# A change to a kernel

A Trainium2 kernel in raw Bass. Each change is traced through the code before it is run; then its result is given, and at the end why.

## The inputs

From the reference program:

~~~python
D_MODEL = 1024
BATCH = 1
SEQ = 256
DEPTH = 2
DEC_BATCH = 8
DEC_SEQ = 4
PAST_LEN = 2048
PAGE_SIZE = 128
D_MIX = D_MODEL
D_A = D_MIX // 4
D_B = D_MIX // 4
D_C = D_MIX // 4
D_D = D_MIX - D_A - D_B - D_C
CONV_A_W = 31
CONV_C_W = 3
CHUNK = 128
N_HEADS_B = 4
HD_B = D_B // N_HEADS_B
POOL_WINDOWS = (2, 4, 8, 16)
N_POOL_GROUPS = 4
POOL_GC = D_D // N_POOL_GROUPS
POOL_PAST = 15
D_IN = 2 * D_A + 2 * D_B + 3 * D_C + D_D
SPLIT_POINTS = (D_A, 2 * D_A, 2 * D_A + D_B, 2 * D_A + 2 * D_B, 2 * D_A + 2 * D_B + D_C,
                2 * D_A + 2 * D_B + 2 * D_C, 2 * D_A + 2 * D_B + 3 * D_C)
D_FF = (7 * D_MODEL) // 2
N_EXPERTS = 8
TOP_K = 2
MOE_BLOCK = 128
N_DENSE = (DEPTH + 1) // 2
N_MOE = DEPTH // 2
ALPHA = (2.0 * DEPTH) ** 0.25
BETA = (8.0 * DEPTH) ** -0.25
LN_EPS = 1e-5
kernel_name = "hymba_conv_gmlp_pool_deepnorm_decode"
~~~

The reference program's inputs, by name, type and shape:

~~~text
x_prompt: float32 [1, 256, 1024]
x_sample: float32 [8, 4, 1024]
state_conv_a: float32 [2, 8, 30, 256]
state_conv_c: float32 [2, 8, 2, 256]
state_pool_d: float32 [2, 8, 15, 256]
ln_in_g: float32 [1024]
ln_in_b: float32 [1024]
w_in: float32 [2, 1024, 2048]
conv_a_w: float32 [2, 31, 256]
conv_a_b: float32 [2, 256]
ln_a_g: float32 [2, 256]
ln_a_b: float32 [2, 256]
ln_v_g: float32 [2, 256]
ln_v_b: float32 [2, 256]
w_s: float32 [2, 4, 128, 128]
b_s: float32 [2, 4, 128]
conv_c_w: float32 [2, 3, 256]
w_pool: float32 [2, 4, 64, 64]
pool_scale: float32 [2, 256]
w_out: float32 [2, 1024, 1024]
ln_mix_g: float32 [2, 1024]
ln_mix_b: float32 [2, 1024]
w_ff_gate: float32 [1, 1024, 3584]
w_ff_up: float32 [1, 1024, 3584]
w_ff_down: float32 [1, 3584, 1024]
w_router: float32 [1, 1024, 8]
w_e_gate: float32 [1, 8, 1024, 3584]
w_e_up: float32 [1, 8, 1024, 3584]
w_e_down: float32 [1, 8, 3584, 1024]
ln_ffn_g: float32 [2, 1024]
ln_ffn_b: float32 [2, 1024]
~~~

## The kernel

This version passes the check below. Parts that the changes do not touch are left out, as marked.

~~~python
from contextlib import ExitStack
import numpy as np
import concourse.bass as bass
from concourse import mybir
ALU = mybir.AluOpType
ACT = mybir.ActivationFunctionType
AX_X = mybir.AxisListType.X
F32 = mybir.dt.float32
F32R = mybir.dt.float32r
I32 = mybir.dt.int32
U32 = mybir.dt.uint32
P = 128
DEPTH, D_MODEL, SEQ, DEC_BATCH, DEC_SEQ = 2, 1024, 256, 8, 4
N_SAMPLE = DEC_BATCH * DEC_SEQ
TOKENS = SEQ + N_SAMPLE
KB = D_MODEL // P
# ... lines 17 to 20 left out
D_FF, N_EXPERTS = 3584, 8
# ... lines 22 to 24 left out
TT = 3
TC = TOKENS + 2
XW = 304
TILE_ROWS = [P, P, TOKENS - 2 * P]
SLOTS = 6
SPLIT = 3
FPC = 2
CH = KB * FPC * P
GROUPS = FB // FPC
GC = 512
# ... lines 35 to 40 stand in the diff
LEVELS = (TOKENS - 1) // W
CAND = LEVELS * N_EXPERTS
N_ITEMS = N_EXPERTS + MAX_EXTRA + 1
PAIRS = N_EXPERTS // 2
# ... lines 45 to 56 left out
Z_BLOCKS = [2, 3, 0, 1, 6, 7, 4, 5, 14, 15, 12, 13, 8, 9, 10, 11]
# ... lines 58 to 68 left out
    at = 2 * KB + layer * VEC_LAYER
# ... lines 70 to 75 left out
    at = 0
# ... lines 77 to 81 left out
def build(nc, t_in, t_out):
    ctx = ExitStack()
    with ctx:
        def sb(name, shape, dt=F32):
            return ctx.enter_context(nc.sbuf_tensor(name, shape, dt))
        def sem(name):
            return ctx.enter_context(nc.semaphore(name))
# ... lines 89 to 100 left out
        ext_at = (nc.sbuf_base + 31) // 32 * 32
# ... lines 102 to 104 left out
        assert ext_at + 2 * 4 * KB * W <= nc.sbuf_base
        work_at = (nc.sbuf_base + 31) // 32 * 32
        work = sb("work", [P, FB * TOKENS])
        assert nc.sbuf_base == work_at + 4 * FB * TOKENS
# ... lines 109 to 111 left out
        odd_at = nc.sbuf_base + (P - nc.sbuf_base) % 512
        ws_t = sb("ws_t", [P, DEPTH, HEADS, CHUNK])
        ws_s = sb("ws_s", [N_SAMPLE, DEPTH, HEADS, N_SAMPLE])
# ... lines 115 to 122 stand in the diff
        w_router = sb("w_router", [P, KB, N_EXPERTS])
        rstd_at = (nc.sbuf_base + 31) // 32 * 32
        rstd_bc = sb("rstd_bc", [P, TC])
        assert nc.sbuf_base == rstd_at + 4 * TC
        scat = nc.alloc_sbuf_tensor_at("scat0", [P, TOKENS], F32R, offset=rstd_at)
        var_tok = sb("var_tok", [P, TT])
        rstd_tok = sb("rstd_tok", [P, TT])
        minus_half = sb("minus_half", [P, TT])
# ... lines 131 to 137 stand in the diff
            v = buf[:, at:at + n]
            if len(dims) == 2:
# ... lines 140 to 143 left out
        at = 0
        acc_a_w, at = part(work, at, MB, TC)
        sig_w, at = part(work, at, MB, TC)
        gv_w, at = part(work, at, MB, TC)
        gu_w, at = part(work, at, MB, TC)
        cc_w, at = part(work, at, MB, TC)
        acc_a, sig, gv, gu, cc = (v[:, :, 0:TOKENS] for v in (acc_a_w, sig_w, gv_w, gu_w, cc_w))
        vn, at = part(work, at, MB, TOKENS)
        sq_s, at = part(work, at, MB, TOKENS)
        acc_c, at = part(work, at, MB, LEN_C)
        sum_a, at = part(work, at, MB, LEN_D)
        sum_b, at = part(work, at, MB, LEN_D)
        v_tok, at = part(work, at, TT, MB * P)
# ... lines 157 to 176 left out
        at = 0
        gate_e, at = part(work, at, 2, GC)
        sel_w, _ = part(bs[:, :, :, :].rearrange("p l b t -> p (l b t)"), 0, TT, W)
        def over_work(name, shape):
# ... lines 181 to 183 left out
            assert at <= FB * TOKENS
            return t
        h_tok_hi = over_work("h_tok_hi", [P, TT, D_MODEL])
        h_tok_lo = over_work("h_tok_lo", [P, TT, D_MODEL])
        sel = over_work("sel", [P, TT, 2 * W])
        at = 0
        def slots_of(x):
            flat = x[:, :, :].rearrange("p k t -> p (k t)")
            return flat[:, 0:2 * KB * W].rearrange("p (e k n) -> p e k n", e=2, k=KB)
        xs_hi, xs_lo = slots_of(x_hi), slots_of(x_lo)
# ... lines 194 to 199 stand in the diff
        a_hi = [v[:, 0:GB * W].rearrange("p (f n) -> p f n", f=GB) for v in (ad_hi, odd_hi)]
        a_lo = [v[:, 0:GB * W].rearrange("p (f n) -> p f n", f=GB) for v in (ad_lo, odd_lo)]
# ... lines 202 to 205 left out
        slot_gate, at = part(ybuf, at, 2)
        item_pos, at = part(ybuf, at, TT, N_ITEMS)
        item_gate, at = part(ybuf, at, TT, N_ITEMS)
        logit, at = part(ybuf, at, TT, N_EXPERTS)
        logit_t, at = part(ybuf, at, TOKENS)
        key, at = part(ybuf, at, TT, N_EXPERTS)
        hot1, at = part(ybuf, at, TT, N_EXPERTS)
        hot2, at = part(ybuf, at, TT, N_EXPERTS)
        chosen, at = part(ybuf, at, TT, N_EXPERTS)
        cand_pos, at = part(ybuf, at, TT, CAND)
        cand_gate, at = part(ybuf, at, TT, CAND)
        col, at = part(ybuf, at, 8, TT)
        counts, at = part(ybuf, at, N_EXPERTS)
        is_extra, at = part(ybuf, at, CAND)
        extra_rank, at = part(ybuf, at, CAND)
        picked, at = part(ybuf, at, MAX_EXTRA, CAND)
        tmp, at = part(ybuf, at, max(MAX_EXTRA, CAND) * CAND)
        tab_f, at = part(ybuf, at, 1 + MAX_EXTRA)
        assert at <= KB * TOKENS
        def const(name, dims=None):
            a, n = cst_at(name)
            v = cst[:, a:a + n]
            return v.rearrange("p (a b) -> p a b", a=dims) if dims else v
        ident = const("ident")
        before = const("before")
# ... lines 231 to 257 left out
        logits_ready, logits_out, logits_turned = sem("logits_ready"), sem("logits_out"), sem("logits_turned")
        h_turned, h_tok_hi_done, h_tok_lo_done = sem("h_turned"), sem("h_tok_hi_done"), sem("h_tok_lo_done")
# ... lines 260 to 265 stand in the diff
        table_ready, chosen_top = sem("table_ready"), sem("chosen_top")
        chunk_done = sem("chunk_done")
# ... lines 268 to 271 left out
        sel_ready, sel_w_ready, gathered = sem("sel_ready"), sem("sel_w_ready"), sem("gathered")
        x_hi_done, x_lo_done = sem("x_hi_done"), sem("x_lo_done")
        sel_turned, scat_ready = sem("sel_turned"), sem("scat_ready")
        e_silu, e_act, a_turned = sem("e_silu"), sem("e_act"), sem("a_turned")
        a_hi_done, a_lo_done = sem("a_hi_done"), sem("a_lo_done")
        y_lo_done, y_hi_done, scattered, added = (sem("y_lo_done"), sem("y_hi_done"), sem("scattered"),
                                            sem("added"))
# ... lines 279 to 288 left out
        for layer in range(DEPTH):
            for j, c in enumerate(Z_CHUNKS):
                stream.append((t_in["w_in"][layer, 0, c], z_ready, 16 * layer + FPC * (j + 1)))
            for j, c in enumerate(OUT_CHUNKS):
                whole.append(len(stream))
                done = (w_out_done, 3 * layer + j + 1) if j < 3 else (proj_ready, KB * (proj_uses + 1))
                stream.append((t_in["w_out"][layer, c, 0], *done))
            proj_uses += 1
            if layer == 0:
# ... lines 298 to 300 left out
                for g in range(GROUPS):
                    done = (down_chunk, FPC * (g + 1)) if g < GROUPS - 1 else (proj_ready, 8 * proj_uses + 8)
# ... lines 303 to 339 left out
        def _(sp):
# ... lines 341 to 370 left out
            n_items = sp.value_load(table[0:1, 0:1], min_val=N_EXPERTS, max_val=N_EXPERTS + MAX_EXTRA)
# ... lines 372 to 376 left out
            y_out = t_out["y_t"].rearrange("(k p) t -> p k t", p=P)
            for q in range(4):
                sp.wait_ge(ln_out, OUT_AT["ffn1"] + 2 * (q + 1))
                sp.dma_start(y_out[:, 2 * q:2 * q + 2, :], h[:, 2 * q:2 * q + 2, :]).then_inc(st_y, 16)
            sp.wait_ge(st_y, 64)
        @block.tensor
        def _(pe):
# ... lines 384 to 431 left out
            def w_parts(out, c, at, hi, lo, first, last):
                slot = cut_no(c) % SPLIT
# ... lines 434 to 437 left out
            def z_first_chunk(c0, i, norm=None):
                c = c0 + i
                slot = cut_no(c) % SPLIT
# ... lines 441 to 482 left out
            def z_block(layer, n, c0):
                if layer == 0 and n == 4:
                    c = c0 + n // FPC
                    slot, at = cut_no(c) % SPLIT, Z_BLOCKS[n] % FPC * P
# ... lines 487 to 593 left out
            def dense(c0, norm):
                first = [(which, f) for which in range(2) for f in range(FPC)]
                pe.wait_ge(lo_done, cut_no(c0) + 2)
                pe.wait_ge(bias_lo, DEFERRED.index("mix0") + 1)
                for k in range(KB):
# ... lines 599 to 601 left out
                    for which, f in first:
                        last = w_parts(bank[2 * f + which][:, 0:TC], c0 + which, k * FPC * P + f * P,
                                       x_hi[:, k, 0:TC], x_lo[:, k, 0:TC], k == 0, k == KB - 1)
                        if k == KB - 1:
                            last.then_inc(up_ready if which else gate_ready, 1)
# ... lines 607 to 691 left out
            def gather_pair(p, q, first=False):
# ... lines 693 to 701 left out
                last.then_inc(gathered, 1)
# ... lines 703 to 710 left out
            def turn_pair(p, q):
                pe.wait_ge(x_rows_in, 32 * p)
# ... lines 713 to 716 left out
                last.then_inc(gathered, 1)
            def gather_one(n, half):
                pe.wait_ge(sel_ready, PAIRS + n - N_EXPERTS + 1)
# ... lines 720 to 725 left out
                last.then_inc(gathered, 1)
            def parts(out, hi, lo, w_at, columns, first, last):
                slot = (CUT0 + w_at) % SPLIT
                for n, (x, w) in enumerate(((hi, w_hi), (hi, w_lo), (lo, w_hi))):
                    ins = mm(out, x, w[slot][:, columns], start=(first and n == 0), stop=(last and n == 2),
# ... lines 731 to 736 left out
            for q in range(4):
                if q >= 2:
# ... lines 739 to 750 stand in the diff
                        pe.wait_ge(lo_done, i * CPI + CUT0 + p + 1)
                        for k in range(KB // 2):
                            kk = half * (KB // 2) + k
                            last = parts(out, xs_hi[:, e, kk, :], xs_lo[:, e, kk, :], p, slice(k * GC, (k + 1) * GC),
                                         kk == 0, kk == KB - 1)
                        last.then_inc(chunk_done, 1)
                def turn(g):
                    pe.wait_ge(e_act, i * E_GROUPS + g + 1)
                    for f in range(GB):
                        last = nc.tensor.transpose(bank[6][:, f * W:(f + 1) * W], gate_e[:, g % 2, f * P:(f + 1) * P],
                                                   ident)
                    last.then_inc(a_turned, 1)
                def down(g, half):
# ... lines 764 to 766 left out
                    for f in range(GB // 2):
                        ff = half * (GB // 2) + f
                        for d in range(2):
                            at = f * D_MODEL + d * 512
                            last = parts(bank[4 + d][:, :], a_hi[g % 2][:, ff, :], a_lo[g % 2][:, ff, :], p,
# ... lines 772 to 784 stand in the diff
                        pe.wait_ge(e_act, i * E_GROUPS + g - 1)
# ... lines 786 to 791 stand in the diff
                    if g == E_GROUPS - 1:
                        turn(g)
                    down(g - 1, 1)
                if after == "pair":
                    turn_pair(x_next, 0)
                    turn_pair(x_next, 1)
                if after == "one":
                    gather_one(i + 1, 0)
                down(E_GROUPS - 1, 0)
                if after == "pair":
                    for q in (2, 3):
# ... lines 803 to 826 stand in the diff
                    out = bank[SCATTER_BANKS[d]][:, 0:TOKENS]
                    for q in of:
                        mm(out, y_hi[q][:, d, :], scat[q][:, :], start=(q == of[0]), stop=False)
# ... lines 830 to 842 stand in the diff
        def _(act):
            A = nc.scalar.activation
# ... lines 845 to 847 left out
            def ln_squares(name, x, sq):
                for b in range(LN_BLOCKS[name]):
                    act.wait_ge(ln_xc, LN_AT[name] + b + 1)
                    A(sq[:, b, :], x[:, b, :], ACT.Square).then_inc(ln_sq, 1)
# ... lines 852 to 865 left out
            def cut(c):
# ... lines 867 to 874 left out
                A(w_hi[n % SPLIT][:, :], ring[c % SLOTS][:, :], ACT.Copy).then_inc(hi_done, 1)
            def bias_parts(bias):
                A(x_hi[:, :, TOKENS:TOKENS + 1], vec[:, bias:bias + KB].unsqueeze(2), ACT.Copy).then_inc(bias_hi, 1)
            def scaled_hi(name, x, g, first=0, last=KB):
                for b in range(first, last):
                    act.wait_ge(ln_xc, LN_AT[name] + b + 1)
                    A(x_hi[:, b, 0:TOKENS], x[:, b, :], ACT.Copy, scale=vec[:, g + b:g + b + 1]).then_inc(in_hi_done, 1)
# ... lines 882 to 886 left out
            def mixer(layer, c0):
# ... lines 888 to 935 left out
                A(v_tok[:, 0:2, :], bank[6][:, :].rearrange("p (t n) -> p t n", t=2), ACT.Copy).then_inc(v_tok_act, 1)
                act.wait_ge(v_turned, 2 * layer + 2)
                A(v_tok[0:N_SAMPLE, 2, :], bank[7][0:N_SAMPLE, 0:MB * P], ACT.Copy).then_inc(v_tok_act, 1)
# ... lines 939 to 972 left out
            def hidden_hi(f):
# ... lines 974 to 976 left out
                A(ad_hi[:, f % 2 * TOKENS:(f % 2 + 1) * TOKENS], act_d[:, f, :], ACT.Copy).then_inc(act_hi_done, 1)
# ... lines 978 to 1007 left out
            for n, (t, half) in enumerate(TURNS):
# ... lines 1009 to 1012 left out
                A(h_tok_hi[0:rows, t, half * 512:(half + 1) * 512], bank[2 + 2 * t + half][0:rows, :],
                  ACT.Copy).then_inc(h_tok_hi_done, 1)
            act.wait_ge(route, 5)
            A(col[:, 2, :], col[:, 2, :], ACT.Exp).then_inc(exp_done, 1)
            def pair_hi(p, q):
                act.wait_ge(gathered, 4 * p + q + 1)
                A(xs_hi[:, :, 2 * q:2 * q + 2, :], bank[2 + q % 2][:, :].rearrange("p (k e n) -> p e k n", k=2, e=2),
                  ACT.Copy).then_inc(x_hi_done, 1)
            def tokens_hi(n, half):
                act.wait_ge(gathered, 4 * PAIRS + 2 * (n - N_EXPERTS) + half + 1)
                A(xs_hi[:, 1, 4 * half:4 * half + 4, :], bank[2 + half][:, :].rearrange("p (k n) -> p k n", k=4),
                  ACT.Copy).then_inc(x_hi_done, 1)
            for q in range(4):
# ... lines 1026 to 1032 stand in the diff
                            act.wait_ge(chunk_done, i * CPI + SPLIT + item_place["gate", g, 1] + 1)
                            if g >= 2:
                                act.wait_ge(a_turned, i * E_GROUPS + g - 1)
                            A(gate_e[:, g % 2, :], bank[2 * (g % 2)][:, :], ACT.Silu).then_inc(e_silu, 1)
                        if kind == "parts":
                            act.wait_ge(a_turned, i * E_GROUPS + g + 1)
                            A(a_hi[g % 2], bank[6][:, :].rearrange("p (f n) -> p f n", f=GB),
                              ACT.Copy).then_inc(a_hi_done, 1)
                    if CUT_AHEAD <= p < CPI:
                        item_arrived(act, i, p)
                        act.wait_ge(chunk_done, i * CPI + p + 1)
                        A(w_hi[(CUT0 + p) % SPLIT][:, :], ring[(START + p) % SLOTS][:, :], ACT.Copy).then_inc(hi_done, 1)
                if after == "pair":
                    pair_hi(x_next, 0)
                    pair_hi(x_next, 1)
                if after == "one":
                    tokens_hi(i + 1, 0)
                def cut_next():
                    for p in range(CUT_AHEAD):
                        item_arrived(act, i + 1, p)
                        act.wait_ge(chunk_done, i * CPI + CPI + p + 1)
                        A(w_hi[(CUT0 + p) % SPLIT][:, :], ring[(START + p) % SLOTS][:, :], ACT.Copy).then_inc(hi_done, 1)
                if n_items is None:
                    cut_next()
# ... lines 1057 to 1077 stand in the diff
            with act.Fori(N_EXPERTS - 1, n_items) as i:
                item(i, 1, "one", None, n_items)
            large_ln("ffn1", r, vec_at("ln_ffn_g", 1), vec_at("ln_ffn_b", 1))
        @block.vector
        def _(dve):
# ... lines 1083 to 1094 left out
            def cut(c):
                n = cut_no(c)
                dve.wait_ge(hi_done, n + 1)
                V.tensor_tensor(w_lo[n % SPLIT][:, :], ring[c % SLOTS][:, :], w_hi[n % SPLIT][:, :].bitcast(F32),
                                ALU.subtract).then_inc(lo_done, 1)
            def bias_parts(bias):
                n = DEFERRED_BIAS.index(bias)
                dve.wait_ge(bias_hi, n + 1)
                V.tensor_tensor(x_lo[:, :, TOKENS:TOKENS + 1], vec[:, bias:bias + KB].unsqueeze(2),
                                x_hi[:, :, TOKENS:TOKENS + 1].bitcast(F32), ALU.subtract).then_inc(bias_lo, 1)
            def scaled_lo(name, x, g, b):
                dve.wait_ge(in_hi_done, in_cuts(name) + b + 1)
                V.scalar_tensor_tensor(out=x_lo[:, b, 0:TOKENS], in0=x[:, b, :], scalar=vec[:, g + b:g + b + 1],
                                       in1=x_hi[:, b, 0:TOKENS].bitcast(F32), op0=ALU.mult,
                                       op1=ALU.subtract).then_inc(in_lo_done, 1)
# ... lines 1110 to 1161 left out
            def mixer(layer, c0):
# ... lines 1163 to 1192 left out
                def sample_sums():
                    for b in range(MB):
                        dve.wait_ge(prods, MB * layer + b + 1)
                        V.tensor_reduce(sample_cols(acc_a[:, b, :]), prod_s[layer][b], AX_X, ALU.add).then_inc(summed_s, 1)
# ... lines 1197 to 1426 left out
            def step(ins):
                steps[0] += 1
                ins.then_inc(route, 1)
                dve.wait_ge(route, steps[0])
            def over_experts(v):
                return v.unsqueeze(2).broadcast_to([P, TT, N_EXPERTS])
            rank8 = const("rank8").unsqueeze(1).broadcast_to([P, TT, N_EXPERTS])
# ... lines 1434 to 1449 left out
            def top(values, hot, best):
                V.tensor_reduce(best, values, AX_X, ALU.max).then_inc(chosen_top, 1)
# ... lines 1452 to 1469 left out
            V.tensor_tensor(chosen[:, :, :], chosen[:, :, :], valid, ALU.mult).then_inc(chosen_ready, 1)
            step(V.tensor_tensor(col[:, 2, :], col[:, 1, :], col[:, 0, :], ALU.subtract))
            dve.wait_ge(pad_ready, 3)
            def tokens_low(*turns):
                for n in turns:
# ... lines 1475 to 1477 left out
                    V.tensor_tensor(h_tok_lo[0:rows, t, at], bank[2 + 2 * t + half][0:rows, :],
                                    h_tok_hi[0:rows, t, at].bitcast(F32), ALU.subtract).then_inc(h_tok_lo_done, 1)
# ... lines 1480 to 1482 left out
            item_p = item_pos[:, :, 0:N_EXPERTS]
# ... lines 1484 to 1490 left out
                        last = V.tensor_scalar(sel[0:rows, t, e * W:(e + 1) * W], const("slot")[0:rows, :],
                                               item_pos[0:rows, t, column], None, ALU.is_equal)
# ... lines 1493 to 1505 left out
            def extra_items():
# ... lines 1507 to 1538 left out
                for src, dst in ((cand_pos, item_pos), (cand_gate, item_gate)):
# ... lines 1540 to 1547 left out
                    yield
                prod = tmp[:, 0:MAX_EXTRA * CAND].rearrange("p (a b) -> p a b", a=MAX_EXTRA)
                step(V.tensor_tensor(prod, picked[:, :, :],
                                     const("cand_expert").unsqueeze(1).broadcast_to([P, MAX_EXTRA, CAND]), ALU.mult))
                yield
                step(V.tensor_reduce(tab_f[:, 1:1 + MAX_EXTRA], prod, AX_X, ALU.add))
                yield
                step(V.tensor_reduce(tab_f[:, 0:1], is_extra[:, :], AX_X, ALU.add))
                yield
# ... lines 1557 to 1562 stand in the diff
                                bank[2 + q % 2][:, :].rearrange("p (k e n) -> p e k n", k=2, e=2),
                                xs_hi[:, :, 2 * q:2 * q + 2, :].bitcast(F32), ALU.subtract).then_inc(x_lo_done, 1)
            def tokens_lo(n, half):
                dve.wait_ge(x_hi_done, 4 * PAIRS + 2 * (n - N_EXPERTS) + half + 1)
                V.tensor_tensor(xs_lo[:, 1, 4 * half:4 * half + 4, :],
                                bank[2 + half][:, :].rearrange("p (k n) -> p k n", k=4),
# ... lines 1569 to 1581 stand in the diff
                            dve.wait_ge(e_silu, i * E_GROUPS + g + 1)
# ... lines 1583 to 1589 stand in the diff
                            if g == 1 and after == "pair":
                                select(bass.ds(2 * x_next, 1), bass.ds(2 * x_next + 1, 1))
                            if g == 3 and after == "pair":
                                dve.wait_ge(row_sums, x_next)
                                V.tensor_scalar(slot_row[:, :], bank[7][:, 300:304:2], float(TOKENS), None,
                                                ALU.add).then_inc(slot_row_ready, 1)
                            if g == 3 and after == "one":
                                select(bass.ds(i + 1, 1))
                        if kind == "parts":
                            dve.wait_ge(a_hi_done, i * E_GROUPS + g + 1)
                            V.tensor_tensor(a_lo[g % 2], bank[6][:, :].rearrange("p (f n) -> p f n", f=GB),
                                            a_hi[g % 2].bitcast(F32), ALU.subtract).then_inc(a_lo_done, 1)
                    if CUT_AHEAD <= p < CPI:
                        dve.wait_ge(hi_done, i * CPI + CUT0 + p + 1)
                        V.tensor_tensor(w_lo[(CUT0 + p) % SPLIT][:, :], ring[(START + p) % SLOTS][:, :],
                                        w_hi[(CUT0 + p) % SPLIT][:, :].bitcast(F32), ALU.subtract).then_inc(lo_done, 1)
# ... lines 1606 to 1609 left out
                if after == "one":
                    tokens_lo(i + 1, 0)
                def cut_next():
                    for p in range(CUT_AHEAD):
                        dve.wait_ge(hi_done, i * CPI + CPI + CUT0 + p + 1)
                        V.tensor_tensor(w_lo[(CUT0 + p) % SPLIT][:, :], ring[(START + p) % SLOTS][:, :],
                                        w_hi[(CUT0 + p) % SPLIT][:, :].bitcast(F32), ALU.subtract).then_inc(lo_done, 1)
                if n_items is None:
                    cut_next()
# ... lines 1619 to 1624 stand in the diff
                                           in0=bank[4 + half][:, :].rearrange("p (k n) -> p k n", k=4),
# ... lines 1626 to 1634 stand in the diff
                    return
                dve.wait_ge(r_start, KB)
                for d in range(KB):
                    dve.wait_ge(scattered, n_scat * KB + d + 1)
                    V.tensor_tensor(r[:, d, :], r[:, d, :], bank[SCATTER_BANKS[d]][:, 0:TOKENS],
                                    ALU.add).then_inc(added, 1)
                if after == "one":
# ... lines 1642 to 1659 stand in the diff
        @block.gpsimd
        def _(pool):
            G = nc.gpsimd
            def layer_norm_root(name):
                n = LNS.index(name)
                pool.wait_ge(ln_ve, n + 1)
                G.tensor_tensor(rstd_tok[:, :], var_tok[:, :], minus_half[:, :], ALU.pow).then_inc(ln_rs, 1)
            G.memset(w_pool[:, :, :, :], 0.0).then_inc(pool_set, 1)
            pool.wait_ge(pool_set, 1)
            def load_past(layer):
                for ext, past, src, done in ((ext_a, PAST_A, "past_a", past_a), (ext_c, PAST_C, "past_c", past_c),
                                             (ext_d, POOL_PAST, "past_d", past_d)):
                    for b in range(MB):
                        v = samples_of(ext, b, past, 0, past)
                        s = t_in[src][layer, b * P:(b + 1) * P]
                        for half in range(2):
                            lo = 4 * half
                            G.dma_start(v[:, lo:lo + 4, :], s[:, lo:lo + 4, :]).then_inc(done, 16)
# ... lines 1678 to 1697 left out
            def store_rows(layer, ext, past, name, done):
                for b in range(MB):
                    G.dma_start(t_out[name + "_p"][layer, b * P:(b + 1) * P], ext[:, b, SEQ:SEQ + past]).then_inc(done, 16)
                    G.dma_start(t_out[name + "_s"][layer, b * P:(b + 1) * P],
                                samples_of(ext, b, past, DEC_SEQ, DEC_SEQ + past)).then_inc(done, 16)
            for layer in range(DEPTH):
# ... lines 1704 to 1711 left out
                for b in range(MB):
                    G.dma_start(t_out["v_p"][layer, b * P:(b + 1) * P], vn[:, b, SEQ - CHUNK:SEQ]).then_inc(st_v, 16)
                    G.dma_start(t_out["v_s"][layer, b * P:(b + 1) * P], vn[:, b, SEQ:TOKENS]).then_inc(st_v, 16)
# ... lines 1715 to 1718 left out
                layer_norm_root(f"mix{layer}")
# ... lines 1720 to 1724 left out
                if layer + 1 == DEPTH:
                    pool.wait_ge(st_v, 64 * DEPTH)
# ... lines 1727 to 1742 stand in the diff
PARAMS = 3 * DEPTH + 1
_OUTS = {"y_t": (D_MODEL, TOKENS), "conv_a_p": (DEPTH, MB * P, PAST_A), "conv_a_s": (DEPTH, MB * P, DEC_BATCH, PAST_A),
# ... lines 1745 to 1753 left out
def constants():
# ... lines 1755 to 1760 left out
    c["slot"] = np.tile(np.arange(W), (P, 1))
    c["rank8"] = np.tile(N_EXPERTS - np.arange(N_EXPERTS), (P, 1))
# ... lines 1763 to 1769 left out
def kernel(**inputs):
# ... lines 1771 to 1774 left out
    rows = np.concatenate([x["x_prompt"].reshape(SEQ, D_MODEL), x["x_sample"].reshape(N_SAMPLE, D_MODEL)])
# ... lines 1776 to 1797 left out
    t_out = {k: nc.dram_tensor(f"out_{k}", s, F32, kind="ExternalOutput").ap() for k, s in _OUTS.items()}
# ... lines 1799 to 1811 left out
~~~

## The check

Each version is built for the chip and then run in the instruction-level simulator with its race detector on. The run must end, and the outputs must be finite and agree with the reference within bounds. A version can fail by a data race, a semaphore race, a deadlock, NaN or inf, wrong values, a read of memory that it has not written, or a refusal by the build. The simulator fills memory that was never written with NaN and refuses most reads of bytes that still belong to an earlier tile. The race detector takes semaphore waits and drains, with what follows from them, as order. Queue order serves between TensorE's matmuls and transposes, except in the row-tile case below; on another engine it does not order a compute instruction's write after an earlier compute instruction's read, whatever the distance. It also counts as data races, when nothing orders them, two engines on one PSUM bank and 32-partition quadrant, reads included; two matmuls from different row tiles of one tiling mode into one bank and quadrant; and two Pool instructions in which different Q7 cores both read or both write the same 16 partitions, the cores being counted from each operand's start partition. A wait on an engine's compute instruction covers its earlier compute instructions. Most reads of SBUF or PSUM bytes last written under another tensor's name are refused, padding included.

## Change 1, to the kernel above

~~~diff
--- before.py
+++ after.py
@@ -35,6 +35,7 @@
 E_GROUPS = D_FF // GC
 GB = GC // P
 CPI = 6 * E_GROUPS
+TABLED = N_EXPERTS - 2
 assert CPI % SLOTS == 0 and CPI % SPLIT == 0
 W = 128
 MAX_EXTRA = 2 * TOKENS // (W + 1)
@@ -115,8 +116,9 @@
         assert odd_at + 2 * 4 * GB * W <= nc.sbuf_base
         num_at = (nc.sbuf_base + 4 * TT * W + 31) // 32 * 32
         bs = sb("bs", [P, DEPTH, MB, TOKENS])
-        assert num_at + 8 * TT <= nc.sbuf_base
+        assert num_at + 32 + 8 * TT <= nc.sbuf_base
         row_num = nc.alloc_sbuf_tensor_at("row_num", [P, TT, 2], F32R, offset=num_at)
+        token_row = nc.alloc_sbuf_tensor_at("token_row", [P, 2, TT], U32, offset=num_at + 32)
         pool_at = (nc.sbuf_base + 31) // 32 * 32
         w_pool = sb("w_pool", [P, DEPTH, MB, P])
         assert pool_at + 128 + 4 * TOKENS <= nc.sbuf_base
@@ -131,7 +133,7 @@
         table = sb("table", [1, 1 + MAX_EXTRA], I32)
         slot_row = sb("slot_row", [P, 2], U32)
         x_rows = nc.alloc_sbuf_tensor_at("x_rows", [P, 2, D_MODEL], F32, offset=h_at)
-        token_rows = nc.dram_tensor("token_rows", [TT * P, D_MODEL], F32, kind="Internal").ap()
+        token_rows = nc.dram_tensor("token_rows", [TT * P + TABLED * W, D_MODEL], F32, kind="Internal").ap()
         bank = [ctx.enter_context(nc.psum_tensor(f"bank{i}", [P, 512], F32)) for i in range(8)]
         def part(buf, at, *dims):
             n = int(np.prod(dims))
@@ -194,6 +196,8 @@
         y_hi = [nc.alloc_sbuf_tensor_at(f"y_hi{e}", [P, KB, W], F32R, offset=o) for e, o in enumerate((ext_at, h_at))]
         y_lo = [nc.alloc_sbuf_tensor_at(f"y_lo{e}", [P, KB, W], F32R, offset=o + 4 * KB * W)
                 for e, o in enumerate((ext_at, h_at))]
+        y_rows = [nc.alloc_sbuf_tensor_at(f"y_rows{e}", [P, D_MODEL], F32, offset=ext_at + 4 * D_MODEL * e) for e in range(2)]
+        mix_rows = [[x_rows[:, 0, :], x_rows[:, 1, :]], [y_rows[0][:, :], y_rows[1][:, :]], [x_rows[:, 0, :], x_rows[:, 1, :]]]
         scat = [scat, nc.alloc_sbuf_tensor_at("scat1", [P, TOKENS], F32R, offset=-(-pool_at // 128) * 128)]
         odd_hi = nc.alloc_sbuf_tensor_at("odd_hi", [P, GB * W], F32R, offset=odd_at)
         odd_lo = nc.alloc_sbuf_tensor_at("odd_lo", [P, GB * W], F32R, offset=odd_at + 4 * GB * W)
@@ -260,6 +264,10 @@
         pad_ready, r_start = sem("pad_ready"), sem("r_start")
         rows_staged, rows_out, row_sums = sem("rows_staged"), sem("rows_out"), sem("row_sums")
         row_num_set = sem("row_num_set")
+        y_out, y_rows_out, token_row_ready = sem("y_out"), sem("y_rows_out"), sem("token_row_ready")
+        y_rows_free = sem("y_rows_free")
+        mix_rows_in, rows_mixed, mix_turned, mix_added = (sem("mix_rows_in"), sem("rows_mixed"), sem("mix_turned"),
+                                                          sem("mix_added"))
         slot_row_ready, x_rows_in = sem("slot_row_ready"), sem("x_rows_in")
         route, exp_done, chosen_ready, pos_ready = (sem("route"), sem("exp_done"),
                                                     sem("chosen_ready"), sem("pos_ready"))
@@ -739,12 +747,28 @@
                     pe.wait_ge(x_lo_done, q - 1)
                 gather_pair(0, q, True)
             pe.sem_inc(chunk_done, SPLIT)
-            pe.sem_inc(added, (PAIRS + 1) * KB)
-            pe.sem_inc(scattered, PAIRS * KB)
-            def item(i, e, x_from, n_scat, after, x_next=None, begun=False):
-                def hidden(kind, g, halves=(0, 1), i=i, e=e, x_from=x_from):
+            pe.sem_inc(added, N_EXPERTS * KB)
+            pe.sem_inc(scattered, (N_EXPERTS - 1) * KB)
+            for s in (sel_w_ready, sel_turned, scat_ready):
+                pe.sem_inc(s, TABLED)
+            for s in (y_hi_done, y_lo_done):
+                pe.sem_inc(s, 2 * TABLED)
+            def turn_mix(n):
+                t, half = n // 2, n % 2
+                rows = TILE_ROWS[t]
+                pe.wait_ge(rows_mixed, t + 1)
+                if n:
+                    pe.wait_ge(mix_added, n)
+                for k in range(4):
+                    kk = 4 * half + k
+                    last = nc.tensor.transpose(bank[7][:, k * P:k * P + rows], mix_rows[t][0][0:rows, kk * P:(kk + 1) * P],
+                                               ident[0:rows, 0:rows])
+                last.then_inc(mix_turned, 1)
+            def item(i, e, x_from, after, x_next=None, tabled=False):
+                n_scat = i if after == "one" else N_EXPERTS - 1
+                def hidden(kind, g):
                     out = bank[2 * (g % 2) + (kind == "up")][:, 0:GC]
-                    for half in halves:
+                    for half in range(2):
                         p = item_place[kind, g, half]
                         if kind == "gate" and g == 0:
                             pe.wait_ge(x_lo_done, x_from + (half + 1 if after == "one" else 2 * half + 2))
@@ -772,13 +796,15 @@
                                          slice(at, at + 512), g == 0 and ff == 0,
                                          g == E_GROUPS - 1 and ff == GB - 1)
                     last.then_inc(chunk_done, 1)
-                hidden("gate", 0, (1,) if begun else (0, 1))
-                pe.wait_ge(sel_w_ready, i + 1)
-                pe.wait_ge(added, (n_scat + 1) * KB)
-                for t in range(TT):
-                    rows = TILE_ROWS[t]
-                    last = nc.tensor.transpose(bank[7][:, t * P:t * P + rows], sel_w[0:rows, t, :], ident[0:rows, 0:rows])
-                last.then_inc(sel_turned, 1)
+                hidden("gate", 0)
+                if not tabled:
+                    pe.wait_ge(sel_w_ready, i + 1)
+                    pe.wait_ge(added, (n_scat + 1) * KB)
+                    for t in range(TT):
+                        rows = TILE_ROWS[t]
+                        last = nc.tensor.transpose(bank[7][:, t * P:t * P + rows], sel_w[0:rows, t, :],
+                                                   ident[0:rows, 0:rows])
+                    last.then_inc(sel_turned, 1)
                 hidden("up", 0)
                 for g in range(1, E_GROUPS):
                     if g >= 2:
@@ -786,6 +812,8 @@
                     hidden("gate", g)
                     if g == 3 and after == "pair":
                         number_rows(x_next)
+                    if after == "hold" and not tabled:
+                        turn_mix(g - 1)
                     turn(g - 1)
                     hidden("up", g)
                     down(g - 1, 0)
@@ -803,24 +831,18 @@
                         pe.wait_ge(x_lo_done, 4 * x_next + q - 1)
                         turn_pair(x_next, q)
                 down(E_GROUPS - 1, 1)
-                if after == "pair":
-                    hidden("gate", 0, (0,), i + 1, 0, 4 * x_next)
                 if after == "one":
                     gather_one(i + 1, 1)
-                if after == "hold":
+                if after != "one":
                     return
                 pe.wait_ge(scat_ready, i + 1)
                 of = (0, 1)
                 for d in range(KB):
                     if d % 4 == 0:
                         pe.wait_ge(y_lo_done, i * 2 + d // 4 + 1)
-                    if d == 5 and after == "pair":
-                        pe.wait_ge(x_lo_done, 4 * x_next + 3)
-                    if d == 6 and after == "pair":
-                        pe.wait_ge(x_lo_done, 4 * x_next + 4)
-                    if d == 5 and after == "one":
+                    if d == 5:
                         pe.wait_ge(x_lo_done, 4 * PAIRS + 2 * (i + 1 - N_EXPERTS) + 1)
-                    if d == 6 and after == "one":
+                    if d == 6:
                         pe.wait_ge(x_lo_done, 4 * PAIRS + 2 * (i + 1 - N_EXPERTS) + 2)
                     if d == 7:
                         pe.wait_ge(added, (n_scat + 1) * KB + 1)
@@ -830,13 +852,13 @@
                         last = mm(out, y_lo[q][:, d, :], scat[q][:, :], start=False, stop=(q == of[-1]))
                     last.then_inc(scattered, 1)
             for j in range(PAIRS - 1):
-                item(2 * j, 0, 4 * j, j + PAIRS, "hold", begun=j > 0)
-                item(2 * j + 1, 1, 4 * j, j + PAIRS, "pair", j + 1)
-            item(N_EXPERTS - 2, 0, 4 * (PAIRS - 1), N_EXPERTS - 1, "hold", begun=True)
+                item(2 * j, 0, 4 * j, "hold", tabled=True)
+                item(2 * j + 1, 1, 4 * j, "pair", j + 1, tabled=True)
+            item(N_EXPERTS - 2, 0, 4 * (PAIRS - 1), "hold")
             pe.wait_ge(table_ready, 1)
             n_items = pe.value_load(table[0:1, 0:1], min_val=N_EXPERTS, max_val=N_EXPERTS + MAX_EXTRA)
             with pe.Fori(N_EXPERTS - 1, n_items) as i:
-                item(i, 1, 2 * i, i, "one")
+                item(i, 1, 2 * i, "one")
             for _ in ln_sums("ffn1", r, sq_l, lambda b: pe.wait_ge(added, n_items * KB + b + 1)):
                 pass
         @block.scalar
@@ -1026,7 +1048,7 @@
                 pair_hi(0, q)
             for s in (st_a, st_c, st_d):
                 act.wait_ge(s, 64 * DEPTH)
-            def item(i, e, after, x_next=None, n_items=None):
+            def item(i, e, after, x_next=None, n_items=None, tabled=False):
                 for p in range(CPI + 1):
                     for kind, g in before_split(p):
                         if kind == "silu":
@@ -1057,21 +1079,28 @@
                 else:
                     with act.If(i < n_items - 1):
                         cut_next()
+                if after == "pair":
+                    pair_hi(x_next, 2)
+                    pair_hi(x_next, 3)
                 act.wait_ge(chunk_done, i * CPI + SPLIT + CPI)
+                if tabled:
+                    act.wait_ge(y_rows_free, i + 1)
+                    for half in range(2):
+                        A(y_rows[e][:, 512 * half:512 * half + 512], bank[4 + half][:, :], ACT.Copy).then_inc(y_out, 1)
+                    return
                 act.wait_ge(scat_ready, i + 1)
                 if e:
                     act.wait_ge(r_start, KB)
+                else:
+                    act.wait_ge(mix_turned, 4)
                 for half in range(2):
                     A(y_hi[e][:, 4 * half:4 * half + 4, :], bank[4 + half][:, :].rearrange("p (k n) -> p k n", k=4),
                       ACT.Copy, scale=slot_gate[:, e:e + 1]).then_inc(y_hi_done, 1)
-                if after == "pair":
-                    pair_hi(x_next, 2)
-                    pair_hi(x_next, 3)
                 if after == "one":
                     tokens_hi(i + 1, 1)
             with act.Fori(0, PAIRS - 1) as j:
-                item(2 * j, 0, "hold")
-                item(2 * j + 1, 1, "pair", j + 1)
+                item(2 * j, 0, "hold", tabled=True)
+                item(2 * j + 1, 1, "pair", j + 1, tabled=True)
             item(N_EXPERTS - 2, 0, "hold")
             act.wait_ge(table_ready, 1)
             n_items = act.value_load(table[0:1, 0:1], min_val=N_EXPERTS, max_val=N_EXPERTS + MAX_EXTRA)
@@ -1557,6 +1586,27 @@
                 step(V.tensor_scalar(tab_f[:, 0:1], tab_f[:, 0:1], float(N_EXPERTS), None, ALU.add))
                 yield
                 V.tensor_copy(table[0:1, :], tab_f[0:1, :]).then_inc(table_ready, 1)
+                yield
+                step(V.tensor_scalar(key[:, :, :], rank8, float(N_EXPERTS - TABLED), None, ALU.is_gt))
+                yield
+                step(V.scalar_tensor_tensor(out=logit[:, :, :], in0=item_p, scalar=float(W), in1=key[:, :, :],
+                                            op0=ALU.is_lt, op1=ALU.mult))
+                yield
+                step(V.tensor_scalar(key[:, :, :], rank8, -float(W), float(TT * P + W * N_EXPERTS - TOKENS),
+                                     ALU.mult, ALU.add))
+                yield
+                step(V.tensor_tensor(key[:, :, :], key[:, :, :], item_p, ALU.add))
+                yield
+                step(V.tensor_tensor(key[:, :, :], key[:, :, :], logit[:, :, :], ALU.mult))
+                yield
+                for which, at in ((hot1, 6), (chosen, 7)):
+                    step(V.tensor_tensor(logit[:, :, :], key[:, :, :], which[:, :, :], ALU.mult))
+                    yield
+                    step(V.tensor_reduce(col[:, at, :], logit[:, :, :], AX_X, ALU.add))
+                    yield
+                step(V.tensor_tensor(col[:, 7, :], col[:, 7, :], col[:, 6, :], ALU.subtract))
+                yield
+                V.tensor_scalar(token_row[:, :, :], col[:, 6:8, :], float(TOKENS), None, ALU.add).then_inc(token_row_ready, 1)
             def pair_lo(p, q):
                 dve.wait_ge(x_hi_done, 4 * p + q + 1)
                 V.tensor_tensor(xs_lo[:, :, 2 * q:2 * q + 2, :],
@@ -1569,13 +1619,29 @@
                                 xs_hi[:, 1, 4 * half:4 * half + 4, :].bitcast(F32), ALU.subtract).then_inc(x_lo_done, 1)
             for q in range(4):
                 pair_lo(0, q)
-            def item(i, e, n_scat, after, x_next=None, n_items=None, beside=iter(())):
-                for t in range(TT):
-                    rows = TILE_ROWS[t]
-                    last = V.tensor_scalar(sel_w[0:rows, t, :], const("slot")[0:rows, :],
-                                           item_pos[0:rows, t, bass.ds(i, 1)], item_gate[0:rows, t, bass.ds(i, 1)],
-                                           ALU.is_equal, ALU.mult)
-                last.then_inc(sel_w_ready, 1)
+            def mix(t):
+                rows = TILE_ROWS[t]
+                first, second = mix_rows[t]
+                dve.wait_ge(mix_rows_in, 32 * (t + 1))
+                V.tensor_scalar(first[0:rows, :], first[0:rows, :], col[0:rows, 4, t:t + 1], None, ALU.mult)
+                V.scalar_tensor_tensor(out=first[0:rows, :], in0=second[0:rows, :], scalar=col[0:rows, 5, t:t + 1],
+                                       in1=first[0:rows, :], op0=ALU.mult, op1=ALU.add).then_inc(rows_mixed, 1)
+            def add_mix(n):
+                t, half = n // 2, n % 2
+                rows = TILE_ROWS[t]
+                dve.wait_ge(mix_turned, n + 1)
+                part_r = r[:, 4 * half:4 * half + 4, t * P:t * P + rows]
+                V.tensor_tensor(part_r, part_r, bank[7][:, :].rearrange("p (k n) -> p k n", k=4)[:, :, 0:rows],
+                                ALU.add).then_inc(mix_added, 1)
+            def item(i, e, after, x_next=None, n_items=None, beside=iter(()), tabled=False):
+                n_scat = i if after == "one" else N_EXPERTS - 1
+                if not tabled:
+                    for t in range(TT):
+                        rows = TILE_ROWS[t]
+                        last = V.tensor_scalar(sel_w[0:rows, t, :], const("slot")[0:rows, :],
+                                               item_pos[0:rows, t, bass.ds(i, 1)], item_gate[0:rows, t, bass.ds(i, 1)],
+                                               ALU.is_equal, ALU.mult)
+                    last.then_inc(sel_w_ready, 1)
                 for p in range(CPI + 1):
                     for kind, g in before_split(p):
                         if kind == "act":
@@ -1583,7 +1649,12 @@
                             dve.wait_ge(chunk_done, i * CPI + SPLIT + item_place["up", g, 1] + 1)
                             V.tensor_tensor(gate_e[:, g % 2, :], gate_e[:, g % 2, :], bank[2 * (g % 2) + 1][:, :],
                                             ALU.mult).then_inc(e_act, 1)
-                            if g == 0:
+                            if after == "hold" and not tabled:
+                                if g:
+                                    add_mix(g - 1)
+                                if g in (0, 2, 4):
+                                    mix(g // 2)
+                            if g == 0 and not tabled:
                                 dve.wait_ge(sel_turned, i + 1)
                                 V.tensor_scalar(scat[e][:, :], bank[7][:, 0:TOKENS], 0.0, None, ALU.is_gt)
                                 V.tensor_reduce(slot_gate[:, e:e + 1], bank[7][:, 0:TOKENS], AX_X, ALU.max).then_inc(scat_ready, 1)
@@ -1619,6 +1690,11 @@
                 else:
                     with dve.If(i < n_items - 1):
                         cut_next()
+                if after == "pair":
+                    pair_lo(x_next, 2)
+                    pair_lo(x_next, 3)
+                if tabled:
+                    return
                 for half in range(2):
                     dve.wait_ge(y_hi_done, i * 2 + half + 1)
                     V.scalar_tensor_tensor(out=y_lo[e][:, 4 * half:4 * half + 4, :],
@@ -1626,9 +1702,6 @@
                                            scalar=slot_gate[:, e:e + 1],
                                            in1=y_hi[e][:, 4 * half:4 * half + 4, :].bitcast(F32), op0=ALU.mult,
                                            op1=ALU.subtract).then_inc(y_lo_done, 1)
-                if after == "pair":
-                    pair_lo(x_next, 2)
-                    pair_lo(x_next, 3)
                 if after == "one":
                     tokens_lo(i + 1, 1)
                 if after == "hold":
@@ -1642,18 +1715,18 @@
                     V.memset(scat[0][:, :].bitcast(F32), 0.0)
             V.tensor_copy(row_num[:, :, :], const("row_no").unsqueeze(2).broadcast_to([P, TT, 2])).then_inc(row_num_set, 1)
             beside = extra_items()
-            item(0, 0, PAIRS, "hold", beside=beside)
-            item(1, 1, PAIRS, "pair", 1, beside=beside)
+            item(0, 0, "hold", beside=beside, tabled=True)
+            item(1, 1, "pair", 1, beside=beside, tabled=True)
             for _ in beside:
                 pass
             with dve.Fori(1, PAIRS - 1) as j:
-                item(2 * j, 0, j + PAIRS, "hold")
-                item(2 * j + 1, 1, j + PAIRS, "pair", j + 1)
-            item(N_EXPERTS - 2, 0, N_EXPERTS - 1, "hold")
+                item(2 * j, 0, "hold", tabled=True)
+                item(2 * j + 1, 1, "pair", j + 1, tabled=True)
+            item(N_EXPERTS - 2, 0, "hold")
             dve.wait_ge(table_ready, 1)
             n_items = dve.value_load(table[0:1, 0:1], min_val=N_EXPERTS, max_val=N_EXPERTS + MAX_EXTRA)
             with dve.Fori(N_EXPERTS - 1, n_items) as i:
-                item(i, 1, i, "one", None, n_items)
+                item(i, 1, "one", None, n_items)
             ln_centre("ffn1", r)
             ln_variance("ffn1")
             ln_scale("ffn1", r)
@@ -1727,16 +1800,33 @@
                     pool.wait_ge(ln_xn, OUT_AT["mix1"] + KB)
                     for v in (h_tok_hi, h_tok_lo, sel):
                         G.memset(v[:, 2, :].bitcast(F32), 0.0).then_inc(pad_ready, 1)
+                    pool.sem_inc(y_rows_free, 2)
                     for t in range(TT):
                         pool.wait_ge(rows_staged, t + 1)
                         G.dma_start(token_rows[t * P:(t + 1) * P, :], x_rows[:, t % 2, :]).then_inc(rows_out, 16)
                     pool.wait_ge(rows_out, 16 * TT)
-                    for pair in range(1, PAIRS):
-                        pool.wait_ge(slot_row_ready, pair)
-                        for e in range(2):
-                            G.indirect_dma_start(
-                                out=x_rows[:, e, :], out_offset=None, in_=token_rows[:, :],
-                                in_offset=bass.IndirectOffsetOnAxis(slot_row[:, e:e + 1], 0)).then_inc(x_rows_in, 16)
+                    def fetch(out, at, done):
+                        G.indirect_dma_start(out=out, out_offset=None, in_=token_rows[:, :],
+                                             in_offset=bass.IndirectOffsetOnAxis(at, 0)).then_inc(done, 16)
+                    for i in range(TABLED):
+                        if i % 2:
+                            pair = i // 2 + 1
+                            pool.wait_ge(slot_row_ready, pair)
+                            for e in range(2):
+                                fetch(x_rows[:, e, :], slot_row[:, e:e + 1], x_rows_in)
+                        pool.wait_ge(y_out, 2 * (i + 1))
+                        at = TT * P + i * W
+                        G.dma_start(token_rows[at:at + W, :], y_rows[i % 2][:, :]).then_inc(y_rows_out, 16)
+                        pool.wait_ge(y_rows_out, 16 * (i + 1))
+                        pool.sem_inc(y_rows_free, 1)
+                    pool.wait_ge(token_row_ready, 1)
+                    pool.wait_ge(gathered, 4 * PAIRS)
+                    for t in range(TT):
+                        if t == 2:
+                            pool.wait_ge(mix_turned, 2)
+                        rows = TILE_ROWS[t]
+                        for c in range(2):
+                            fetch(mix_rows[t][c][0:rows, :], token_row[0:rows, c, t:t + 1], mix_rows_in)
                 layer_norm_root(f"ffn{layer}")
             for s in (st_a, st_c, st_d, st_v):
                 pool.wait_ge(s, 64 * DEPTH)
~~~

### Trace

1. The diff in order, with TOKENS=288, W=128, KB=8, CPI=42, E_GROUPS=7.
 - `TABLED` = 6.
 - `token_row` is placed at `num_at + 32`, behind an enlarged assert.
 - `token_rows` in DRAM grows to 384+768 = 1152 rows.
 - `y_rows[0..1]` alias `y_hi[0]`/`y_lo[0]` at `ext_at`; `mix_rows` names `x_rows`, `y_rows`, `x_rows`.
 - New semaphores: `y_out`, `y_rows_out`, `token_row_ready`, `y_rows_free`, `mix_rows_in`, `rows_mixed`, `mix_turned`, `mix_added`.
 - TensorE: up-front `sem_inc`s, `turn_mix` into bank 7, no selection turns or scatters for items 0-5, and the early `begun` chunk removed.
 - ScalarE: tabled items copy banks 4 and 5 to `y_rows`; item 6 waits `mix_turned` 4.
 - VectorE: row-number arithmetic, `mix`, `add_mix`, tabled items without y parts.
 - Pool: stores of `y_rows`, then gathers into `mix_rows`.

2. Do the aliases fit? `y_hi[0]` has 4·8·128 = 4096 bytes, and `y_rows[0]` has 4·1024 = 4096. `y_rows[1]` therefore starts exactly where `y_lo[0]` does. `token_row` takes 4·2·3 = 24 bytes at +32, and `row_num` takes 24 bytes below it. The assert covers `num_at + 32 + 24`. No overlap here.

3. Are the gather indices in bounds? For expert e, `rank8` = 8-e. The key is -128(8-e) + (384+1024-288) + pos = 128e + 96 + pos. Adding 288 gives 384 + 128e + pos. The largest tabled case, e=5 and pos=127, gives 1151, the last row. Experts 6 and 7 have rank 2 and 1, which fail `is_gt` 2.0, so they give 288. Row 288 is row 32 of tile 2, which is stored from the `x_rows` staging as all 128 rows. Its values depend on left-out staging; `pad_ready` memsets of tile 2 suggest padding zeros. `col[:, 7]` first holds the sum over `chosen`, and the subtraction of `col[:, 6]` leaves the second choice. Each of these up to the subtraction goes through `step`, so each has its wait.

4. Does the `y_rows` ring hold? Pool issues `pool.sem_inc(y_rows_free, 2)`. ScalarE waits i+1: 1 and 2 pass at once. Item 2 needs 3, which Pool gives after `pool.wait_ge(y_rows_out, 16)`. Item 5 needs 6, given after store 3. Each buffer is overwritten only after the store two items earlier has landed. Closed.

5. Does Pool block the next pair? At i=1 it waits `slot_row_ready` 1, raised in item 1 at g=3, before it waits `y_out` 4. TensorE's `turn_pair` in item 1 needs only `x_rows_in`, and item 0's `y_out` 2 comes from ScalarE without that. i=3 and i=5 serve pairs 2 and 3 the same way. No cycle.

6. Are banks 4 and 5 overwritten before the ScalarE copy? In the next item, `down(0,0)` follows `turn(0)`, which waits `e_act`. That follows `e_silu`, which ScalarE raises after its copies. ScalarE's completion covers its earlier instructions. Closed.

7. Do the mix gathers and turns of item 6 line up? Pool waits `y_rows_out` 96, `token_row_ready` and `gathered` 16 before filling `x_rows` and `y_rows`. Tile 2 reuses `x_rows` after `mix_turned` 2, when n=0 and n=1 have read tile 0. VectorE mixes at g=0, 2, 4. TensorE turns n=0..5 at g=1..6, and n=2 at g=3 needs `rows_mixed` 2, raised at g=2. `add_mix(g-1)` follows at g. The final `add_mix(5)` is at g=6. Counts close, with no deadlock. `y_hi[0]` is rewritten only after `mix_turned` 4, so after the turns of `y_rows[0]`; `y_rows[1]`'s reader, `mix(1)`, precedes `rows_mixed` 2. Closed.

8. Is `mix` ordered within itself? Its two instructions are:
 `V.tensor_scalar(first[0:rows, :], first[0:rows, :], col[0:rows, 4, t:t + 1], None, ALU.mult)`
 `V.scalar_tensor_tensor(out=first[0:rows, :], in0=second..., in1=first[0:rows, :], ...)`.
 The first reads and writes `first`. The second reads it and writes it again. The first carries no `then_inc`, and no `wait_ge` stands between them. For t=0 both touch all 4096 bytes of `x_rows[:, 0, :]` on 128 partitions. The Trainium skill's VectorE page says that the per-instruction drain does not make a same-engine read after write safe, and that a semaphore does. The check also says that off TensorE, queue order does not order a write after an earlier read. Both the read of the product and the overwrite of the input are unordered. This is reached on every run in item 6, at g=0, on trip t=0, and again for t=1 and t=2.

9. Is bank 7 free when `turn_mix(0)` writes it? In item 6 the selection turns fill bank 7, and VectorE reads it with `V.tensor_scalar(scat[e]..., bank[7][:, 0:TOKENS], ...)` and `V.tensor_reduce(slot_gate...)`. In VectorE order the act step for g=0 first runs `mix(0)`, which raises `rows_mixed` to 1, and only then reaches those two reads. `turn_mix(0)` waits `rows_mixed` 1, and for n=0 it waits no `mix_added`. The reads raise `scat_ready`, which TensorE does not await in a held item.

10. Can another TensorE wait close step 9? Before `turn_mix(0)` stands `hidden("gate", 1)`, which waits `lo_done` for its weight chunks. If gate 1 is in places 4 and 5, its cuts need chunk_done only up to i·CPI+6. The act step for g=0 needs up 0's last chunk, place 3, so i·CPI+7. Those cuts then precede the reads on VectorE. `item_place` and `before_split` are left out, so this order is inferred. On it, the transposes into bank 7 are unordered with the VectorE reads in the same quadrants: a second race, and one that can also spoil `scat` and `slot_gate`.

11. Does `add_mix` race on `r`? It updates `r` with no `r_start` wait, while the scatter adds do wait `r_start` ≥ 8. The producer of `r_start` is left out, so this stays open and carries no weight.

12. Could another failure come earlier? Items 0 to 5 showed sound counts in steps 4 to 6. The preloaded counts also agree: `scat_ready` 6 plus item 6's one gives the awaited 7, `y_hi_done` 12 plus 1 gives 13, and `added` 64 equals (7+1)·8 for item 6's wait. New vector operands are fp32 SBUF, with one PSUM input in `add_mix`, which is legal. No earlier fault is printed.

13. Weighing: the surest fault, on any schedule, is the in-place pair in `mix` with no semaphore between. The bank 7 overlap after `rows_mixed` follows shortly and has the same class. The forecast is a data race detected in item 6.

Verdict before the run: it fails with a data race (chance of passing: 4 in 100).

### Result

The version failed with a semaphore race.

~~~text
SemaphoreRace: DVE (I-13542) waits for semaphore $188 mix_rows_in >= 32, which can be met by Pool (I-14247) (incremented it to 16), Pool (I-14250) (incremented it to 32) and also by Pool (I-14253) (incremented it to 48), Pool (I-14256) (incremented it to 64): on hardware the wait may pass after either.
~~~

## Trying a fix

The message says that VectorE's wait for `mix_rows_in` 32, in `mix(0)`, can be met by other increments than tile 0's. Pool issues tile 0's two gathers (up to 16 and 32) and, with no wait between, tile 1's two (48 and 64). A DMA's engines finish independently, so tile 1's increments can fill the count while tile 0's rows are still landing. The change's `fetch(mix_rows[t][c]...)` loop set this off. Tile 2 slips likewise: `mix_turned` 2 does not imply 64. Pool must await each tile's full count before the next gathers; that covers all three without more semaphores. Steps 8 and 9 name two further faults: `mix` needs a wait between its instructions, and the bank 7 reads must precede `rows_mixed`. Step 11's missing `r_start` wait is likely harmless, but is supplied.

~~~diff
--- before.py
+++ after.py
@@ -1624,5 +1624,5 @@
                 first, second = mix_rows[t]
                 dve.wait_ge(mix_rows_in, 32 * (t + 1))
-                V.tensor_scalar(first[0:rows, :], first[0:rows, :], col[0:rows, 4, t:t + 1], None, ALU.mult)
+                step(V.tensor_scalar(first[0:rows, :], first[0:rows, :], col[0:rows, 4, t:t + 1], None, ALU.mult))
                 V.scalar_tensor_tensor(out=first[0:rows, :], in0=second[0:rows, :], scalar=col[0:rows, 5, t:t + 1],
                                        in1=first[0:rows, :], op0=ALU.mult, op1=ALU.add).then_inc(rows_mixed, 1)
@@ -1630,4 +1630,5 @@
                 t, half = n // 2, n % 2
                 rows = TILE_ROWS[t]
+                dve.wait_ge(r_start, KB)
                 dve.wait_ge(mix_turned, n + 1)
                 part_r = r[:, 4 * half:4 * half + 4, t * P:t * P + rows]
@@ -1650,4 +1651,8 @@
                             V.tensor_tensor(gate_e[:, g % 2, :], gate_e[:, g % 2, :], bank[2 * (g % 2) + 1][:, :],
                                             ALU.mult).then_inc(e_act, 1)
+                            if g == 0 and not tabled:
+                                dve.wait_ge(sel_turned, i + 1)
+                                V.tensor_scalar(scat[e][:, :], bank[7][:, 0:TOKENS], 0.0, None, ALU.is_gt)
+                                V.tensor_reduce(slot_gate[:, e:e + 1], bank[7][:, 0:TOKENS], AX_X, ALU.max).then_inc(scat_ready, 1)
                             if after == "hold" and not tabled:
                                 if g:
@@ -1655,8 +1660,4 @@
                                 if g in (0, 2, 4):
                                     mix(g // 2)
-                            if g == 0 and not tabled:
-                                dve.wait_ge(sel_turned, i + 1)
-                                V.tensor_scalar(scat[e][:, :], bank[7][:, 0:TOKENS], 0.0, None, ALU.is_gt)
-                                V.tensor_reduce(slot_gate[:, e:e + 1], bank[7][:, 0:TOKENS], AX_X, ALU.max).then_inc(scat_ready, 1)
                             if g == 1 and after == "pair":
                                 select(bass.ds(2 * x_next, 1), bass.ds(2 * x_next + 1, 1))
@@ -1828,4 +1829,5 @@
                         for c in range(2):
                             fetch(mix_rows[t][c][0:rows, :], token_row[0:rows, c, t:t + 1], mix_rows_in)
+                        pool.wait_ge(mix_rows_in, 32 * (t + 1))
                 layer_norm_root(f"ffn{layer}")
             for s in (st_a, st_c, st_d, st_v):
~~~

Each tile's increments now follow the full count before them, so waits for 32, 64 and 96 have one meaning. `step` orders the two halves of `mix`, and `rows_mixed` now follows the bank 7 reads. Pool's waits need only its own DMAs, so no cycle arises. The `route` count goes on by three, in unrolled item 6 only. Left risks are the left-out producer of `r_start`, the reuse of `col`, `hot1` and `logit`, and the contents of row 288. Chance of passing: 75 in 100.

The patched version passed the check.

The run confirms that, with all four edits together, the semaphore race is gone and none that it hid shows; the patched version was not run on a chip. The patch cures the fault, giving up the overlap of tile 0's and tile 1's gathers. "Pool must await" is too strong: a semaphore per tile at `fetch` and `mix` would serve. No edit was tested alone, and the `r_start` wait guesses at a left-out producer.

## Why change 1 failed

The rule is in the Trainium skill's DMA page: a DMA's 16 is made of separate +1s from engines that finish independently, so two DMAs in flight on one semaphore can fill each other's count. The two gathers of one tile may share, because their wait takes their full total. Before the change, `x_rows_in` was safe: Pool issued the next pair's gathers only after `slot_row_ready`, which came after TensorE's wait for the previous pair's full total.

An increment that a wait does not count is safe once it is ordered after the wait, as those of `x_rows_in` are, or after the increments that the wait counts. Pool's own wait gives tile 1's and tile 2's gathers that order. A chip would be exposed too: `mix(0)` could scale rows that have not landed. The page reports stale data in that situation; this kernel on a chip is not run.

The trace in hindsight. Step 7 went wrong. It took "Pool waits ... before filling" and "Counts close" as enough, and never asked which DMAs can supply `mix_rows_in >= 32`. Step 12's "No earlier fault is printed" falls with it: the `wait_ge` stands directly before the pair blamed in step 8, so VectorE meets it first. Step 12 also calls the new vector operands fp32, but the output `token_row` is `U32`; the failure does not turn on that. Step 13 and the verdict inherit the miss: they forecast a data race, while the run reports a semaphore race.

Step 8's unordered pair is nevertheless a real hazard by the VectorE page and the stated check, though the message does not report it. The patched version waits between the two instructions through `step`. Steps 9 and 10 are likely right, but no run tested them alone, and step 10 rests on the unseen `item_place` and `before_split`. The patched version puts the bank 7 reads before `mix(0)`, so `rows_mixed` 1 covers them.

To carry over. When a change makes one semaphore count several DMAs, list those in flight at each wait; a threshold below their full total does not show that the earlier ones landed, unless the later ones' increments are ordered after the wait or after the increments that the wait counts. Do this for the wait itself before checking the instructions behind it.
